# A change to a kernel

A Trainium2 kernel in Tile. Each change is traced through the code before it is run; then its result is given, and at the end why.

## The inputs

From the reference program:

~~~python
D_MODEL = 1024
BATCH = 1
SEQ = 256
DEPTH = 2
N_A_LAYERS = DEPTH // 2
N_B_LAYERS = DEPTH - N_A_LAYERS
HEAD_DIM = 64
SB_HEADS = D_MODEL // HEAD_DIM
NSA_HEADS = D_MODEL // HEAD_DIM
NSA_KV_GROUPS = 4
NSA_HPG = NSA_HEADS // NSA_KV_GROUPS
CMP_LEN = 32
CMP_STRIDE = 16
CMP_HIDDEN = 256
SEL_LEN = 64
SEL_TOPK = 16
WINDOW = 512
D_FF = 4 * D_MODEL
ROPE_THETA = 500000.0
ROT_DIM = HEAD_DIM // 4
Q_BLOCK = 128
NORM_EPS = 1e-5
NEG = -1e30
FORCED_SCORE = 1e6
kernel_name = "yoco_stickbreaking_nsa_hybrid"
_drawn_inputs = setup_inputs
def setup_inputs(seed: int = 0) -> dict:
    key = jax.random.key(seed)
    ks = jax.random.split(key, 16)
    f32 = jnp.float32
    def w(k, shape, fan_in):
        return jax.random.normal(k, shape, f32) * fan_in ** -0.5
    x = jax.random.normal(ks[0], (BATCH, SEQ, D_MODEL), f32)
    norm_gain = 1.0 + 0.02 * jax.random.normal(ks[1], (DEPTH, 2, D_MODEL), f32)
    sb_w_qkv = w(ks[2], (N_A_LAYERS, D_MODEL, 3 * SB_HEADS * HEAD_DIM), D_MODEL)
    sb_w_o = w(ks[3], (N_A_LAYERS, SB_HEADS * HEAD_DIM, D_MODEL), SB_HEADS * HEAD_DIM)
    kv_norm = 1.0 + 0.02 * jax.random.normal(ks[4], (D_MODEL,), f32)
    nsa_w_kv = w(ks[5], (D_MODEL, 3 * 2 * NSA_KV_GROUPS * HEAD_DIM), D_MODEL)
    cmp_pos = 0.1 * jax.random.normal(ks[6], (2, CMP_LEN, HEAD_DIM), f32)
    cmp_w1 = w(ks[7], (2, CMP_LEN * HEAD_DIM, CMP_HIDDEN), CMP_LEN * HEAD_DIM)
    cmp_w2 = w(ks[8], (2, CMP_HIDDEN, HEAD_DIM), CMP_HIDDEN)
    nsa_w_q = w(ks[9], (N_B_LAYERS, D_MODEL, NSA_HEADS * HEAD_DIM + 3 * NSA_HEADS), D_MODEL)
    nsa_gate_b = 0.1 * jax.random.normal(ks[10], (N_B_LAYERS, 3 * NSA_HEADS), f32)
    nsa_w_o = w(ks[11], (N_B_LAYERS, NSA_HEADS * HEAD_DIM, D_MODEL), NSA_HEADS * HEAD_DIM)
    mlp_w1 = w(ks[12], (DEPTH, D_MODEL, D_FF), D_MODEL)
    mlp_w2 = w(ks[13], (DEPTH, D_FF, D_MODEL), D_FF)
    final_norm = 1.0 + 0.02 * jax.random.normal(ks[14], (D_MODEL,), f32)
    return {"x": x, "norm_gain": norm_gain, "sb_w_qkv": sb_w_qkv, "sb_w_o": sb_w_o,
            "kv_norm": kv_norm, "nsa_w_kv": nsa_w_kv, "cmp_pos": cmp_pos, "cmp_w1": cmp_w1,
            "cmp_w2": cmp_w2, "nsa_w_q": nsa_w_q, "nsa_gate_b": nsa_gate_b, "nsa_w_o": nsa_w_o,
            "mlp_w1": mlp_w1, "mlp_w2": mlp_w2, "final_norm": final_norm}
def setup_inputs(seed=0):
    import zlib
    import numpy as np
    out = dict(_drawn_inputs(seed))
    spreads = {}
    factors = {'kv_norm': 8.0, 'cmp_pos': 3.185, 'nsa_gate_b': 6.347, 'final_norm': 2.868}
    for name, (base, spread) in spreads.items():
        noise = np.random.default_rng([zlib.crc32(name.encode()), seed]).standard_normal(out[name].shape)
        drawn = base * np.exp(spread * noise) if base else spread * noise
        out[name] = __import__('jax').numpy.asarray(drawn.astype(out[name].dtype))
    for name, factor in factors.items():
        out[name] = (out[name] * factor).astype(out[name].dtype)
    return out
~~~

## The kernel

This version passes the check below. Parts that the changes do not touch are left out, as marked.

~~~python
from contextlib import ExitStack
import concourse.bass as bass
import concourse.tile as tile
from concourse import mybir
from concourse._compat import with_exitstack
F32 = mybir.dt.float32
F32R = mybir.dt.float32r
BF16 = mybir.dt.bfloat16
AF = mybir.ActivationFunctionType
OP = mybir.AluOpType
AX = mybir.AxisListType
P = 128
D = 1024
T = 2
NK = D // P
NH = 16
DH = 64
NP = NH // 2
NG = 4
NC = 15
DFF = 4096
NFC = 16
NGN = 6
NV = 4
EPS = 1e-5
NEG = -1e30
GELU_C = 2.0 * 0.7978845608028654
FEWER = tuple(range(2, 14))
C_ID, C_CA, C_CAP, C_ANY, C_COS, C_SIN, C_BLK, C_PW, C_END = (
    0, 128, 256, 640, 642, 674, 706, 710, 711)
SEG = P + 1
ROW = 3 * SEG
INS = (
# ... lines 34 to 38 left out
NSA = (
# ... lines 40 to 54 left out
def hybrid_kernel(ctx, tc, x, xca, xcb, eye, gcols, gfin, wqk, wva, wvb, wo0, wkv, wq, wg, rot, wo1, w1, w2, cw1, cw2, cpos, gate_b, cmask, consts, out):
    nc = tc.nc
    cp = ctx.enter_context(tc.tile_pool(name="cp", bufs=1))
    wp = ctx.enter_context(tc.tile_pool(name="wp", bufs=3))
    sp = ctx.enter_context(tc.tile_pool(name="sp", bufs=2))
    ps = ctx.enter_context(tc.tile_pool(name="ps", bufs=4, space=bass.MemoryType.PSUM))
    nc.scalar.preload_act_table_set("natural_log_exp_and_others")
    def f32(a):
        return a.bitcast(F32)
    def big(shape, dt, name):
        return cp.tile(shape, dt, tag="e", name=name, bufs=3)
    def pair(shape, name):
        return cp.tile([P, 2, *shape], F32R, tag="x", name=name, bufs=2)
    def bank(name, dt=F32):
        return ps.tile([P, 512], dt, tag="a", name=name, bufs=4)
    def bank2(name):
        return ps.tile([P, 512], F32, tag="z", name=name, bufs=4)
    stream = []
    def feed(src, n, plain=False):
        stream.append((src, n, plain))
        return len(stream) - 1
    made, raws = [], {}
    ahead = [0]
    cur, at = [-1], [0, 0]
    mixed = {}
    sums = []
    def fetch():
        while ahead[0] < len(stream) and stream[ahead[0]][2]:
            ahead[0] += 1
        if ahead[0] < len(stream):
            j = ahead[0]
            src, n, _ = stream[j]
            raws[j] = big([P, n], F32, "raw") if j == NV - 1 else wp.tile([P, n], F32, tag="raw", name="raw", bufs=4)
            if j in mixed:
                nc.sync.dma_start(raws[j][:, 0:1536], src[:, 512:2048])
            elif j >= NV:
                nc.sync.dma_start(raws[j], src)
            ahead[0] += 1
    def v_load(j, a, b):
        q = 2 * j + a // D
        src = wva[4 * j + a // 512] if q < 3 else wvb[q - 3]
        nc.sync.dma_start(raws[j][:, a:b], src)
    pinned = [False]
    def dve(ins):
        if pinned[0]:
            tc.keep_in_program_order(ins)
    def cast(dh, dl, src, r):
        nc.scalar.copy(dh[:, r], src[:, r])
        dve(nc.vector.tensor_sub(dl[:, r], src[:, r], f32(dh[:, r])))
    owed = []
    def split(pin=False):
        j, c = at
        src, n, plain = stream[j]
        if plain:
            made.append([wp.tile([P, n], F32, tag=f"w{a}", name="wc", bufs=3) for a in "hl"])
            for a in range(2):
                nc.sync.dma_start(made[j][a], src[a])
            at[:] = (j + 1, 0)
            return
        if c == 0:
            made.append((wp.tile([P, n], F32R, tag="wh", name="wh", bufs=3),
                         wp.tile([P, n], F32R, tag="wl", name="wl", bufs=3)))
        if j in mixed:
            h, lo = made[j]
            raw = raws[j]
            tx, th, tl = mixed[j]
            t = tx.rearrange("p a q -> p (a q)")
            if c == 0:
                cast(h, lo, raw, slice(0, 1536))
                at[:] = (j, 1024)
            else:
                dve(nc.vector.tensor_add(tx[:, 2], tx[:, 1], raw[:, 0:512]))
                dve(nc.vector.tensor_add(tx[:, 3], tx[:, 2], raw[:, 1024:1536]))
                fetch()
                for r in (slice(0, D), slice(D, 2 * D)):
                    owed.append((th, tl, t, r))
                at[:] = (j + 1, 0)
            return
        m = n // 4 if j < 2 else n // 2
        r = slice(c, c + m)
        h, lo = made[j]
        ins = nc.scalar.copy(h[:, r], raws[j][:, r])
        if pin:
            tc.keep_in_program_order(ins)
        dve(nc.vector.tensor_sub(lo[:, r], raws[j][:, r], f32(h[:, r])))
        at[:] = (j, c + m) if c + m < n else (j + 1, 0)
        if c + m == n:
            fetch()
    def pay(k=1):
        for _ in range(min(k, len(owed))):
            cast(*owed.pop(0))
            if len(owed) % 2 == 0 and sums:
                for part in sums.pop(0)():
                    part()
    def W(i, n=None, keep=None):
        while at[0] < i or at[0] == i and n is not None and at[1] < n or at[0] == i and n is None:
            split()
        cur[0] = max(cur[0], i if keep is None else keep)
        return made[i]
    def step(k=1, end=None, pin=False):
        for _ in range(k):
            if at[0] < min(cur[0] + 3, end or len(stream)):
                split(pin)
    i_v = [feed(None, 2 * D) for j in range(NV)]
    i_qk = [feed(wqk[p], 2048) for p in range(NP)]
    i_o0 = [[feed(wo0[n, i], 2048) for n in range(2)] for i in range(2)]
    def feed_mlp(layer):
        wa, wb = [], []
        for c in range(NFC):
            wa.append(feed(w1[layer, c], 2048))
            if 0 < c < NFC - 1:
                wb.append(feed(w2[layer, c - 1], 2048))
        return wa, wb + [feed(w2[layer, c], 2048) for c in (NFC - 2, NFC - 1)]
    i_m = [feed_mlp(0)]
    i_kv, i_c, i_q, i_o1 = [{} for _ in range(3)], [{}, {}], {}, [{}, {}]
    for f, *a in NSA:
        if f == "kv":
            i_kv[a[0]][a[1]] = feed(wkv[a[0], a[1]], 2048)
        elif f == "cw" and a[1] == 0:
            i_c[a[0]] = feed(cw1[a[0]], 2048, True)
        elif f == "q" and a[1] == 0:
            i_q[a[0]] = feed(wq[a[0]], 2048)
        elif f == "o" and a[1] not in i_o1[a[0]]:
            i_o1[a[0]][a[1]] = feed(wo1[a[1], a[0]], 2048)
    i_m.append(feed_mlp(1))
    strict = [False]
    def pe(ins):
        if strict[0]:
            tc.keep_in_program_order(ins)
    def mm3(o, a, b, first, last):
        pe(nc.tensor.matmul(o, a[0], b[0], start=first, stop=False, skip_group_check=True))
        pe(nc.tensor.matmul(o, a[0], b[1], start=False, stop=False, skip_group_check=True))
        pe(nc.tensor.matmul(o, a[1], b[0], start=False, stop=last, skip_group_check=True))
    def mm(o, a, b, first, last):
        pe(nc.tensor.matmul(o, a, b, start=first, stop=last, skip_group_check=True))
    def tr(o, a):
        pe(nc.tensor.transpose(o, a, ident))
    def wide(o, a, xt, k, part, first, last):
        if part == 0:
            mm(o, a[0], xt[2][:, k, :, :], first, False)
        else:
            mm(o[:, 0:T * P], a[1], xt[0][:, k, :], False, last)
    def tok(xt, k, t):
        return xt[0][:, k, t * P:(t + 1) * P], xt[1][:, k, t * P:(t + 1) * P]
    def both(xt, k):
        return xt[0][:, k, :], xt[1][:, k, :]
    def cut(hl, a, b):
        return hl[0][:, a:b], hl[1][:, a:b]
    zero = cp.tile([P, 512], BF16, name="zero")
    nc.vector.memset(zero, 0.0)
    ident = cp.tile([P, P], F32, name="ident")
    hres = [cp.tile([P, D], F32, name=f"hres{t}") for t in range(T)]
    gc = cp.tile([P, NGN * NK], F32, name="gc")
    cst = cp.tile([P, C_END], F32, name="cst")
    cbf = cp.tile([P, 2 * P], BF16, name="cbf")
    ident_b, cam_b = cbf[:, 0:P], cbf[:, P:2 * P]
    ident_r = cp.tile([P, P], F32R, name="ident_r")
    cmb = cp.tile([P, 3 * P], BF16, name="cmb")
    npow = cst[:, C_PW:C_PW + 1]
    def var_of(parts_):
        ss = sp.tile([P, 2], F32, name="ss")
        for i, src in enumerate(parts_):
            sq = sp.tile([P, D], F32, name="sq", tag="y")
            tc.keep_in_program_order(
                nc.scalar.activation(sq[:, 0:src.shape[1]], src, AF.Square, accum_out=ss[:, i:i + 1]))
        v = sp.tile([P, 1], F32, name="v", bufs=4)
        if len(parts_) == 2:
            nc.vector.tensor_add(ss[:, 0:1], ss[:, 0:1], ss[:, 1:2])
        nc.vector.tensor_scalar(v, ss[:, 0:1], 1.0 / D, EPS, op0=OP.mult, op1=OP.add)
        return v
    def rstd_of(*parts_):
        r = sp.tile([P, 1], F32, name="r", bufs=4)
        nc.gpsimd.tensor_tensor(r, var_of(parts_), npow, op=OP.pow)
        return r
    def xt_tr(half, bk=bank2):
        pt = [bk(f"pt{b}").rearrange("p (j q) -> p j q", j=2) for b in range(2)]
        for b in range(2):
            for j in range(2):
                k = 4 * half + 2 * j + b
                for t in range(T):
                    nc.tensor.transpose(pt[b][:, j, t * P:(t + 1) * P], hres[t][:, k * P:(k + 1) * P], ident)
        return pt
    def xt_evac(pt, half, gi, xt):
        for j in range(2):
            for b in range(2):
                k = 4 * half + 2 * j + b
                g = gc[:, gi * NK + k:gi * NK + k + 1]
                nc.scalar.activation(xt[0][:, k, :], pt[b][:, j, :], AF.Copy, scale=g)
                nc.vector.scalar_tensor_tensor(xt[1][:, k, :], pt[b][:, j, :], g, f32(xt[0][:, k, :]),
                                               op0=OP.mult, op1=OP.subtract)
    def xt_tiles(tag):
        xp = cp.tile([P, NK, 2, T * P], F32R, tag="x", name=f"x{tag}", bufs=2)
        return xp[:, :, 0, :], xp[:, :, 1, :], xp
    def o_evac(oT, po, p):
        nc.scalar.copy(oT[0][:, p, :], po[:, 0:T * P])
        nc.vector.tensor_sub(oT[1][:, p, :], po[:, 0:T * P], f32(oT[0][:, p, :]))
    def res(n, t, a, r=None, c=slice(0, 512)):
        hv = hres[t][:, n * 512 + c.start:n * 512 + c.stop]
        a = a[:, c]
        if r is None:
            nc.vector.tensor_add(hv, a, hv)
        else:
            nc.vector.scalar_tensor_tensor(hv, a, r, hv, op0=OP.mult, op1=OP.add)
    def out_proj(oT, idx, hooks):
        acc = [[None, None], [None, None]]
        order = [(0, n, kk) for ks in (range(3), range(3, 4)) for n in range(2) for kk in ks]
        order += [(1, 0, 0), (1, 0, 1), (1, 0, 2), (1, 1, 0), (1, 0, 3), (1, 1, 1), (1, 1, 2), (1, 1, 3)]
        for q, (i, n, kk) in enumerate(order):
# ... lines 263 to 266 left out
            if q in (0, 2, 4, 6, 8, 10, 12, 14):
                step(pin=q >= 7)
            k = 4 * i + kk
            for t in range(T):
# ... lines 271 to 276 left out
    def mlp(layer, gi, xt, mid, late, ap):
        wa, wb = i_m[layer]
        tps = [pair([2 * D], "tp"), ap.tile([P, 2, 2 * D], F32R, name="tq", bufs=1)]
        def sum_up(i):
            j = wb[FEWER[i]]
            src = stream[j][0]
            tx = big([P, 4, 512], F32, "tx")
            parts_ = (lambda: nc.gpsimd.dma_start(tx[:, 0:2], src[:, 0:512][:, None, :].to_broadcast([P, 2, 512])),
                      lambda: nc.gpsimd.dma_start(tx[:, 0:2], src[:, 512:1536].rearrange("p (a q) -> p a q", a=2),
                                                  accum_op=OP.add))
            mixed[j] = tx, tps[i % 2][:, 0], tps[i % 2][:, 1]
            return parts_
        for c in FEWER:
            mixed[wb[c]] = None
        sums[:] = [lambda i=i: sum_up(i) for i in range(len(FEWER))]
        bank_of = {}
        last_few = FEWER[-1]
        plain = ((2, 1, 0, 512), (2, 3, 0, 1536), (4, 0, 0, 512), (4, 2, 0, 1536),
                 (5, 0, 0, 0), (5, 2, 0, 1024), (3, 4, 0, 0), (3, 5, 0, 1024))
        fewer = ((1, 1, 0, 0), (2, 3, 0, 1024), (3, 7, 0, 512), (5, 5, 1, 0),
                 (7, 4, 1, 512), (6, 6, 1, 1024), (4, 2, 1, 1536))
        def product(m, a, kind, o, hT, c, q=slice(0, 512), o_bank=None, first=False):
            w = W(wb[c])
            if kind:
                pay(len(owed))
                w = mixed[wb[c]][1:]
            if o_bank is None:
                first = m not in bank_of
                if first:
                    bank_of[m] = bank(f"acc{m}") if 2 <= m <= 5 else zs[{1: 1, 6: 3, 7: 2}[m]]
                o_bank = bank_of[m]
            mm3(o_bank[:, q], (hT[0][:, a, :], hT[1][:, a, :]), cut(w, o + q.start, o + q.stop), first,
                c == NFC - 1 or c == last_few and m in (1, 6, 7))
        def second(c, hT, part):
            ps_ = fewer if c in FEWER else plain
            for e in (ps_[:4], ps_[4:], ps_[4:6], ps_[6:])[part]:
                product(*e, hT, c)
        zs = []
        def begin(c, keep=None):
            w = W(wa[c], keep=keep)
            pu = [bank2(f"pu{f}") for f in range(2)]
            begun[c] = w, pu
            if c < 2:
                products(c, [(f, k, i) for k in range(NK // 2) for f in range(2) for i in range(2)])
        begun = {}
        parts = {}
        def products(c, ks):
            w, pu = begun[c]
            for j, (f, k, i) in enumerate(ks):
                if j % 16 == 0 and (c or j):
                    step()
                wide(pu[f], cut(w, k * 256 + f * P, k * 256 + (f + 1) * P), xt, k, i, k == 0, k == NK - 1)
                if k == NK - 1 and i:
                    evac(c, f, pu[f])
        def evac(c, f, pu):
            if c not in parts:
                parts[c] = ap.tile([P, 2, 512], F32, name="mr", bufs=1), ap.tile([P, 512], F32, name="mu")
            r, u = parts[c]
            with tc.high_priority(offset=300):
                nc.scalar.copy(r[:, f, :], pu)
            if f:
                dve(nc.vector.tensor_add(u.rearrange("p (f q) -> p f q", f=2), r[:, :, 0:256], r[:, :, 256:512]))
        def hidden(c, between=lambda i: None):
            r, u = parts.pop(c)
            few = c in FEWER
            uv = u.rearrange("p (f q) -> p f q", f=2)
            dve(nc.vector.scalar_tensor_tensor(uv, uv, 0.0, rb[:, None, :].to_broadcast([P, 2, T * P]), op0=OP.max, op1=OP.mult))
            hx = ap.tile([P, 8, P], F32, name="hx")
            nc.scalar.activation(hx[:, 0:4, :].rearrange("p a q -> p (a q)"), u, AF.Square)
            between(0)
            hh = ap.tile([P, 8, P], F32R, name="hh", bufs=3)
            hl = ap.tile([P, 8, P], F32R, name="hl", bufs=3)
            if few:
                dve(nc.vector.tensor_sub(hx[:, 4:6], hx[:, 0:1].to_broadcast([P, 2, P]), hx[:, 1:3]))
                dve(nc.vector.tensor_sub(hx[:, 6], hx[:, 5], hx[:, 1]))
                dve(nc.vector.tensor_add(hx[:, 7], hx[:, 3], hx[:, 6]))
                r = slice(1, 8)
            else:
                dve(nc.vector.tensor_sub(hx[:, 4:6], hx[:, 1:4:2], hx[:, 0:4:2]))
                r = slice(0, 6)
            nc.scalar.copy(hh[:, r], hx[:, r])
            between(1)
            dve(nc.vector.tensor_sub(hl[:, r], hx[:, r], f32(hh[:, r])))
            return hh, hl
        def fold():
            c0, c1 = slice(0, 512), slice(512, 1024)
            y = sp.tile([P, D], F32, name="fold", tag="y")
            u2, u3 = y[:, c0], y[:, c1]
            nc.scalar.copy(u2, bank_of[1])
            nc.vector.tensor_add(hres[1][:, c0], bank_of[1], hres[1][:, c0])
            nc.vector.tensor_add(u2, bank_of[6], u2)
            nc.vector.tensor_sub(u3, u2, bank_of[7])
            nc.vector.tensor_sub(hres[1][:, c1], hres[1][:, c1], u2)
            nc.vector.tensor_add(hres[0][:, c0], hres[0][:, c0], u3)
            nc.vector.tensor_sub(hres[0][:, c1], hres[0][:, c1], u3)
        begin(0)
        pt = xt_tr(1, bank)
        begin(1)
        xt_evac(pt, 1, gi, xt)
        strict[0] = True
        rest = [(f, k, i) for f in range(2) for i in range(2) for k in range(NK // 2, NK)]
        held = []
        rb = ap.tile([P, T * P], F32, name="rb", bufs=1)
        rs_ = [rstd_of(hres[t]) for t in range(T)]
        for two in zip(*[sums.pop(0)() for _ in range(3)]):
            for part in two:
                tc.keep_in_program_order(part())
        products(0, rest)
        products(1, rest[:8])
        pr = bank("pr")
        for t in range(T):
            mm(pr[:, t * P:(t + 1) * P], rs_[t].to_broadcast([P, P]), ident, t == 0, True)
        with tc.high_priority(offset=300):
            nc.scalar.copy(rb, pr[:, 0:T * P])
            first_two = [(0, hidden(0))]
        products(1, rest[8:])
        z1 = begun[1][1]
        with tc.high_priority(offset=300):
            first_two.append((1, hidden(1)))
        begin(2, wb[0])
        z0 = begun[2][1]
        zs += [z0[0], z0[1], z1[0], z1[1]]
        products(2, [(f, k, i) for f in range(2) for i in range(2) for k in range(NK)])
        prev = 2, hidden(2)
        for it in first_two:
            for i in range(2):
                step()
                second(*it, i)
        done = None
        for c in range(3, NFC):
            pinned[0] = c < NFC - 1
            pu = [zs[0], zs[2]] if c == 3 else [zs[0], zs[0]]
            keep = wb[done[0]] if done and done[0] not in FEWER else None
            begun[c] = W(wa[c], keep=keep), pu
            products(c, [(0, k, i) for i in range(2) for k in range(NK)])
            if done:
                step()
                second(*done, 1 if c < NFC - 1 else 2)
            W(wa[c])
            pay(2)
            products(c, [(1, k, i) for i in range(2) for k in range(NK)])
            if c < NFC - 1:
                W(wb[c - 1])
                prev_ = prev
                prev = c, hidden(c, lambda i: step())
                second(*prev_, 0)
                done = prev_
                if c == NFC - 2:
                    late()
            else:
                second(*done, 3)
                held.append(prev)
                prev = c, hidden(c)
                fold()
        pinned[0] = False
        held.append(prev)
        strict[0] = False
        def hook(i, t, n, q, a):
            res(n, t, a, None, q if q.start else slice(0, 512))
            if t == 0 and n == 1:
                res(1, 1, a)
            mid(i, t, n, q)
        whole = slice(0, 512)
        by_n = [(t, n, whole) for n in range(2) for t in range(T)]
        by_t = [(t, n, whole) for t in range(T) for n in range(2)][:-1] + [(1, 1, slice(0, 256)), (1, 1, slice(256, 512))]
        which = {(0, 0): plain[2:4], (0, 1): plain[4:6], (1, 0): plain[0:2], (1, 1): plain[6:8]}
        order = by_t if layer else by_n
        for t, n, q in order[:3]:
            step()
            for e in which[t, n]:
                product(*e, held[0][1], held[0][0], q)
        for i, (t, n, q) in enumerate(order):
            es = which[t, n]
            own = bank2("accq") if q.start else None
            for c, hT in held[i < 3:]:
                for e in es:
                    product(*e, hT, c, q, own if own is not None else bank_of[e[0]], own is not None and c == held[0][0] and e is es[0])
            hook(i, t, n, q, own if own is not None else bank_of[es[0][0]])
    def layer0(ap):
        warm = bank2("warm")
        for i in range(9):
            mm(warm, zero[:, 0:P], zero, True, True)
        xt = xt_tiles("a")
        v = big([P, T, D], F32, "v0")
        pv = [[bank(f"pv{t}{n}") for n in range(2)] for t in range(T)]
        def v_proj(k):
            j, kk = divmod(k, 2)
            for n in range(2):
                w = W(i_v[j], kk * D + (n + 1) * 512)
                if n == 0:
                    step(2 if k > 2 else 1, NV if k < 6 else len(stream))
                for t in range(T):
                    mm3(pv[t][n], tok(xt, k, t), cut(w, kk * D + n * 512, kk * D + (n + 1) * 512),
                        k == 0, k == NK - 1)
        xin = big([P, NK, T * P], F32, "xin")
        def x_load(k, m):
            nc.sync.dma_start(xin[:, k:k + m, :].rearrange("p k q -> p (k q)"), xca[k] if m == 1 else xcb)
        def x_cut(k, m):
            for k in range(k, k + m):
                g = gc[:, k:k + 1]
                if k == 0:
                    nc.vector.tensor_scalar(xt[0][:, k, :], xin[:, k, :], g, None, op0=OP.mult)
                else:
                    nc.scalar.activation(xt[0][:, k, :], xin[:, k, :], AF.Copy, scale=g)
                nc.vector.scalar_tensor_tensor(xt[1][:, k, :], xin[:, k, :], g, f32(xt[0][:, k, :]),
                                               op0=OP.mult, op1=OP.subtract)
        for j in range(NV):
            fetch()
        nc.scalar.dma_start(gc, gcols)
        x_load(0, 1)
# ... lines 487 to 502 left out
        craw = ap.tile([P, 3 * P], F32, name="craw", bufs=1)
# ... lines 504 to 515 left out
        go_on = ap.tile([P, 2 * ROW], BF16, name="go_on", bufs=1)
# ... lines 517 to 522 left out
        rbq = ap.tile([P, 2, T * P], F32, name="rbq", bufs=1)
        pr = bank2("pr")
        for t in range(T):
            mm(pr[:, t * P:(t + 1) * P], rstd[t].to_broadcast([P, P]), ident, t == 0, True)
        nc.vector.tensor_scalar(rbq[:, 0, :], pr[:, 0:T * P], 0.125, None, op0=OP.mult)
        nc.vector.tensor_copy(rbq[:, 1, :], pr[:, 0:T * P])
# ... lines 529 to 535 left out
        def proj(p, hooks={}):
            w = W(i_qk[p])
            qkT = ap.tile([P, 2, T * P], F32, name="qkT", bufs=3)
            for half in range(2):
                qk = bank("qk") if p else bank2("qk")
                for j in range(2 * NK):
                    if j == 0:
                        step()
                    for f in hooks.get(2 * NK * half + j, ()):
                        f()
# ... lines 546 to 548 left out
                lo = ap.tile([P, T * P], F32, name="qlo", bufs=2)
                o = qkT[:, half, :]
                with tc.high_priority(offset=300):
                    nc.scalar.copy(lo, qk[:, T * P:2 * T * P])
                    nc.vector.tensor_add(o, qk[:, 0:T * P], lo)
                    (nc.vector if half else nc.gpsimd).tensor_tensor(o, o, rbq[:, half], op=OP.mult)
            live[p] = qkT
        def scores(p):
# ... lines 557 to 559 left out
            for hd in range(2):
                r = slice(hd * DH, (hd + 1) * DH)
                mm(z[hd][:, 0:256], qT[r, P:2 * P], kT[r, :], True, False)
            for hd in range(2):
                r = slice(hd * DH, (hd + 1) * DH)
                mm(z[hd][:, 256:384], qT[r, 0:P], kT[r, 0:P], False, True)
            e = ap.tile([P, 2 * ROW], F32, name="sbe", bufs=3)
            nc.gpsimd.memset(e.rearrange("p (b c) -> p b c", b=6)[:, :, P:SEG], NEG)
# ... lines 568 to 572 left out
            s = ap.tile([P, 2 * ROW], F32, name="sbs", bufs=2)
            nc.scalar.activation(s, e, AF.Exp)
            nc.scalar.activation(s, s, AF.Ln, bias=1.0)
            nc.vector.tensor_tensor_scan(s[:, ::-1], s[:, ::-1], go_on[:, ::-1], 0.0, OP.add, OP.mult)
            nc.vector.tensor_sub(e, e, s)
            nc.scalar.activation(e, e, AF.Exp)
            live[p] = e
        def turn(p):
            e = live[p]
            at = ap.tile([P, 2, 384], F32, name="sbt")
            for hd in range(2):
                pt = bank2("pa")
                for i, b in enumerate((2, 0, 1)):
                    c = hd * ROW + b * SEG
                    nc.tensor.transpose(pt[:, i * P:(i + 1) * P], e[:, c:c + P], ident)
                with tc.high_priority(offset=300):
                    nc.scalar.copy(at[:, hd, :], pt[:, 0:384])
            live[p] = at
        def values(p):
            a = live.pop(p)
            po = bank2("po") if p >= NP - 3 else bank("po")
            for b in range(2):
                for hd in range(2):
                    r = slice(hd * DH, (hd + 1) * DH)
                    cs = slice(p * P + hd * DH, p * P + (hd + 1) * DH)
                    q = (slice(0, 256), slice(256, 384))[b]
                    mm(po[r, b * P:2 * P], v[:, b, cs], a[:, hd, q], b == 0, b == 1)
            with tc.high_priority(offset=300):
                o_evac(oT, po, p)
        do = {"S": scores, "T": turn, "V": values}
        def inside(n):
            h = {}
            for m, k, f, p in INS:
                if m == n:
                    h.setdefault(k, []).append(lambda f=f, p=p: do[f](p))
            return h
        for n in range(NP):
            proj(n, inside(n))
        xn = xt_tiles("n")
        out_proj(oT, i_o0, {**inside(NP), 15: [lambda: xt_evac(xt_tr(0), 0, 1, xn)]})
        return xn
    def nsa(xk, pt0, ap):
        gbs = ap.tile([P, 48], F32, name="gbs")
        nc.scalar.dma_start(gbs, gate_b.to_broadcast([P, 48]))
        pos = ap.tile([P, 2, 16], F32, name="pos")
        nc.scalar.dma_start(pos, cpos)
        cw2s = ap.tile([P, 2, 2, DH], F32, name="cw2s")
        nc.scalar.dma_start(cw2s, cw2)
        cs = ap.tile([P, 2, T * P], F32, name="cs")
        nc.scalar.dma_start(cs, rot)
        graw = ap.tile([P, NK, 48], F32, name="graw", tag="pT", bufs=2)
        nc.scalar.dma_start(graw, wg)
        wgp = ap.tile([P, NK, 2, 48], F32R, name="wgp", tag="pT", bufs=2)
        nc.scalar.copy(wgp[:, :, 0, :], graw)
        nc.vector.tensor_sub(wgp[:, :, 1, :], graw, f32(wgp[:, :, 0, :]))
        raw = big([P, 2, 4, T * P], F32, "kv0")
        bt0 = big([P, 16, DH], F32, "bt")
        kT = big([P, 2, 2, 2, T * P], F32, "kT")
        rb = ap.tile([P, T * P], F32, name="rb")
        vs = [ap.tile([P, 2, 256], F32, name=f"vs{t}") for t in range(T)]
# ... lines 633 to 636 left out
        def swap_halves(a, b):
            nc.sync.dma_start(b[DH:P], a[0:DH])
            nc.sync.dma_start(b[0:DH], a[DH:P])
        def kv_proj(n, i):
# ... lines 641 to 643 left out
            for kk in range(4):
                if n == 0 and i == 0 and kk == 2:
                    pts.append(xt_tr(1))
                    xt_evac(pts[1], 1, 4, xk)
                if kk % 2 == 0:
                    step()
                k = 4 * i + kk
                if n == 2:
# ... lines 652 to 654 left out
                for c in range(4):
                    o = kk * 512 + c * P
                    mm3(pk[n][c // 2][:, c % 2 * 256:c % 2 * 256 + 256], cut(w, o, o + P), both(xk, k),
                        k == 0 and c % 2 == 0, k == NK - 1)
            if n == 0 and i == 0:
                rstd.extend([rstd_of(hres[t]) for t in range(T)])
            if i == 0:
# ... lines 662 to 665 left out
        def scales():
            pr = bank2("pr")
            for t in range(T):
                mm(pr[:, t * P:(t + 1) * P], rstd[t].to_broadcast([P, P]), ident, t == 0, True)
            nc.scalar.copy(rb, pr[:, 0:T * P])
            for c in range(2):
                nc.vector.tensor_tensor(raw[:, 0, 2 * c:2 * c + 2], pk[0][c].rearrange("p (a q) -> p a q", a=2),
                                        rb[:, None, :].to_broadcast([P, 2, T * P]), op=OP.mult)
            swap_halves(raw[:, 0], raw[:, 1])
            nc.gpsimd.tensor_tensor(cs, cs, rb[:, None, :].to_broadcast([P, 2, T * P]), op=OP.mult)
        def rotate(out, src, sign, eng):
            x = ap.tile([P, 2, T * P], F32, name="qx", tag="qx", bufs=2)
            nc.vector.stream_shuffle(x, src, swap)
            eng.tensor_tensor(out, src, cs[:, 0:1, :].to_broadcast([P, 2, T * P]), op=OP.mult)
            sn = cs[:, 1:2, :].to_broadcast([P, 2, T * P])
            if sign > 0:
                nc.vector.tensor_tensor(x, x, sn, op=OP.mult)
                nc.vector.tensor_add(out, out, x)
            else:
                nc.vector.scalar_tensor_tensor(x, x, -1.0, sn, op0=OP.mult, op1=OP.mult)
                nc.vector.tensor_sub(out, x, out)
        def keys_rot(br):
            ku = ap.tile([P, 2, T * P], F32, name="ku", tag="qx", bufs=2)
            nc.scalar.copy(ku, pk[1][br].rearrange("p (a q) -> p a q", a=2))
            rotate(kT[:, 0, br], ku, 1, nc.gpsimd)
            swap_halves(kT[:, 0, br], kT[:, 1, br])
        pools = {"a": bank, "z": bank2}
        M = NG * NC
# ... lines 694 to 696 left out
        def gather(c):
            bt = bt0 if c == 0 else ap.tile([P, 16, DH], F32, name="bt", tag="pT", bufs=2)
            nc.gpsimd.memset(bt[:, :, M:DH], 0.0)
            b = bt[:, :, 0:M].rearrange("p j (g n) -> p j g n", g=NG)
            for hf in range(2):
                for par in range(2):
                    r = slice(hf * DH, (hf + 1) * DH)
                    base = raw[r, int(par != hf), 2 * c, hf:hf + 1]
                    win = bass.AP(tensor=base.tensor, offset=base.offset,
                                  ap=[list(base.ap[0]), [256, 2], [2, 16], [16, NC]])
                    pb = pos[r, c, :][:, None, :, None].to_broadcast([DH, 2, 16, NC])
                    dst = b[r, :, par::2, :].rearrange("p j g n -> p g j n")
                    nc.vector.tensor_tensor(dst, win, pb, op=OP.add)
            blk[c] = bt
        def cw_proj(c, i):
            nonlocal ph
            if c == 0 and i == 0:
                ph = bank("ph")
            w = W(i_c[c])[i]
            for jj in range(8):
                if jj % 4 == 0:
                    step()
                j, r = 8 * i + jj, slice(jj % 2 * DH, (jj % 2 + 1) * DH)
                mm(ph[r, c * 256:(c + 1) * 256], blk[c][:, j, :], w[:, jj * 256:(jj + 1) * 256], c == 0 and j < 2, j > 13)
        gates = ap.tile([P, T, 48], F32, name="gates")
        def gate_proj():
            pg = bank2("pg")
            for k in range(NK):
                mm(pg[0:96, 0:T * P], wgp[:, k].rearrange("p a c -> p (a c)"), xq[0][:, k, :], k == 0, False)
                mm(pg[0:48, 0:T * P], wgp[:, k, 0, :], xq[1][:, k, :], False, k == NK - 1)
            gT = ap.tile([96, T * P], F32, name="gT", tag="pe", bufs=6)
            nc.scalar.copy(gT, pg[0:96, 0:T * P])
            live["gT"] = gT
        def gate_turn():
            pg = bank2("pgt")
            gT = live.pop("gT")
            for t in range(T):
                pe(nc.tensor.transpose(pg[:, t * 96:(t + 1) * 96], gT[:, t * P:(t + 1) * P], ident[0:96, 0:96]))
            g2 = ap.tile([P, T, 96], F32, name="g2", tag="pe", bufs=6)
# ... lines 736 to 740 left out
            nc.scalar.activation(gates, gates, AF.Exp, scale=-1.0)
            nc.vector.tensor_scalar(gates, gates, 1.0, None, op0=OP.add)
            nc.vector.reciprocal(gates, gates)
            nc.vector.tensor_tensor(gates[:, :, 0:NH], gates[:, :, 0:NH],
# ... lines 745 to 747 left out
        def q_proj(g, half, hooks={}):
# ... lines 749 to 752 left out
            for k in range(4 * half, 4 * half + 4):
                if k % 4 == 0:
                    step()
                for f in hooks.get(k, ()):
                    f()
                for j in range(2):
                    mm3(pq[:, j * 256:(j + 1) * 256], cut(w, k * 256 + j * P, k * 256 + (j + 1) * P), both(xq, k),
                        k == 0 and j == 0, k == NK - 1)
            if half:
                pq = live.pop(("q", g)).rearrange("p (j q) -> p j q", j=2)
                nc.scalar.activation(qu[:, g], pq, AF.Copy, scale=0.125)
        def q_rot(g, eng="p"):
            rotate(qr[:, g], qu[:, g], -1, nc.gpsimd if eng == "p" else nc.vector)
        xq = xt_tiles("q")
        def tokens_q(half):
            xt_evac(pts[half], half, 2, xq)
        fold = ap.tile([P, M], F32, name="fold")
        nc.gpsimd.tensor_add(fold, ident[:, 0:M], ident[:, DH:DH + M])
        def gelu():
            hs = sp.tile([P, 512], F32, name="hs", tag="y")
            nc.scalar.copy(hs, ph)
            live["h"] = hs
        def cmp_hid(bk="a"):
            hs = live.pop("h")
            hx = pools[bk]("pht")[:, 0:4 * M]
            for j in range(4):
                mm(hx[:, j * M:(j + 1) * M], hs[:, j * P:(j + 1) * P], fold, j == 0, True)
            hu = ap.tile([P, 4 * M], F32, name="hu")
            nc.scalar.activation(hu, hx, AF.Square, scale=0.044715 ** 0.5)
            nc.vector.scalar_tensor_tensor(hu, hu, 1.0, hx, op0=OP.add, op1=OP.mult)
            nc.vector.tensor_scalar(hu, hu, -25.0, None, op0=OP.max)
            nc.scalar.activation(hu, hu, AF.Exp, scale=-GELU_C)
            nc.scalar.activation(hu, hu, AF.Ln, bias=1.0)
            nc.scalar.activation(hu, hu, AF.Exp, scale=-1.0)
            nc.vector.tensor_mul(hu, hu, hx)
            hv = sp.tile([P, 2 * NG, 4, 16], F32, name="hv", tag="y")
            nc.gpsimd.memset(hv[:, :, :, NC:16], 0.0)
            nc.scalar.copy(hv[:, :, :, 0:NC], hu[:, 2 * M:4 * M].rearrange("p (g n) -> p g n", n=NC)[:, :, None, :]
                           .to_broadcast([P, 2 * NG, 4, NC]))
            live["hid"] = hu[:, 0:2 * M].rearrange("p (e m) -> p e m", e=2), hv
        def cmp_kv():
            hidT, hv = live.pop("hid")
            pc = bank("pkc")
            for e in range(2):
                mm(pc[:, 0:M], w2d[:, e].rearrange("p a d -> p (a d)"), hidT[:, e, :], e == 0, e == 1)
            for hf in range(2):
                r = slice(hf * DH, (hf + 1) * DH)
                nc.vector.tensor_copy(kcb[r, :, 16 * hf:16 * hf + NC], pc[r, 0:M].rearrange("p (g n) -> p g n", g=NG))
            pvc = bank("pvc")
            half = [slice(g % 2 * DH, g % 2 * DH + DH) for g in range(NG)]
            for gp in range(2):
                for e in range(2):
                    for g in (2 * gp, 2 * gp + 1):
                        mm(pvc[half[g], g * DH:(g + 1) * DH], hv[:, e * NG + g].rearrange("p r n -> p (r n)"), cw2s[:, 1, e, :],
                           gp == 0 and e == 0, e == 1)
            for g in range(NG):
                nc.vector.tensor_tensor(vcb[half[g], g], pvc[half[g], g * DH:(g + 1) * DH][:, None, :].to_broadcast([DH, 4, DH]),
                                        cst[half[g], C_BLK:C_BLK + 4][:, :, None].to_broadcast([DH, 4, DH]), op=OP.mult)
        def cmp_scores(hf, bk="z"):
            pc = pools[bk]("pss")
            for i in range(4):
                p = 4 * hf + i
                mm(pc[32 * i:32 * i + 32, 0:T * P], kcb[:, p // 2, :], qu[:, p // 2, p % 2, :], True, False)
            mm(pc[:, 0:T * P], cmb[:, 0:P], cmb[:, P:3 * P], False, True)
            sT = ap.tile([P, T * P], F32, name="sT")
            nc.scalar.copy(sT, pc[:, 0:T * P])
            live["sT", hf] = sT
        def cmp_probs(hf, bk="z"):
# ... lines 821 to 826 left out
            mx = ap.tile([P, n], F32, name="cmx")
            nc.vector.tensor_reduce(mx, pv, axis=AX.X, op=OP.max)
            full = ap.tile([P, n, 16], F32, name="ce", bufs=2)
# ... lines 830 to 834 left out
            sm = ap.tile([P, n], F32, name="csm")
# ... lines 836 to 841 left out
        def cmp_tr(hf, bk="z"):
            pt = pools[bk]("pct")
            e = live.pop(("c", hf))
            for t in range(T):
                tr(pt[:, t * P:(t + 1) * P], e[:, 8 * t:8 * t + 8, :].rearrange("p h n -> p (h n)"))
            nc.scalar.copy(pcT[:, hf, :], pt[:, 0:T * P])
        kcb = ap.tile([P, NG, 32], F32, name="kcb")
        nc.gpsimd.memset(kcb, 0.0)
        w2d = ap.tile([P, 2, 2, DH], F32, name="w2d")
        nc.gpsimd.tensor_copy(w2d, cw2s[:, 0, :, None, :].to_broadcast([P, 2, 2, DH]))
        vcb = ap.tile([P, NG, 4, DH], F32, name="vcb")
        pcT = ap.tile([P, NG // 2, T * P], F32, name="pcT")
        nc.gpsimd.memset(vcb, 0.0)
        nmask = ap.tile([P, 2 * P], F32, name="nmask")
        nc.gpsimd.memset(nmask[:, 0:P], 0.0)
        nc.gpsimd.tensor_scalar(nmask[:, P:2 * P], cst[:, C_CA:C_CA + P], -1.0, None, op0=OP.mult)
        def scores(p, bks="zzzz"):
# ... lines 859 to 865 left out
            nm = ap.tile([P, 2, T, 2], F32, name="nm", bufs=2)
            rs = ap.tile([P, 2, T, 2], F32, name="rs", bufs=3)
            pes = [ap.tile([P, 768], F32, name="pe", bufs=6) for hd in range(2)]
# ... lines 869 to 878 left out
        def weights(p):
            rs, pes = live.pop(("s", p))
            nc.vector.reciprocal(rs, rs)
            gh = gates.rearrange("p t (c h) -> p h t c", c=3)[:, 2 * p:2 * p + 2, :, 1:3]
            nc.vector.tensor_tensor(rs, rs, gh, op=OP.mult)
            for t in (1, 0):
                for hd in range(2):
                    n = P * (t + 1)
                    sv = (pes[hd][:, 512:768], pes[hd][:, 0:512])[t].rearrange("p (b k) -> p b k", b=2)
                    nc.gpsimd.tensor_tensor(sv, sv, rs[:, hd, t, :][:, :, None].to_broadcast([P, 2, n]), op=OP.mult)
            live["e", p] = pes
        def turn(p, bks="aaa"):
            pes = live.pop(("e", p))
            pT = ap.tile([P, 12 * P], F32, name="pT", bufs=2)
# ... lines 893 to 924 left out
        def o_proj(i, n, kk):
            w = W(i_o1[i][n])
            if kk % 2 == 0:
                step()
            k = 4 * i + kk
            for t in range(T):
                if k == 0:
                    acc[n, t] = bank(f"acc{t}{n}")
                mm3(acc[n, t], tok(oT, k, t), cut(w, kk * 512, (kk + 1) * 512), k == 0, k == NK - 1)
        def residual(n, t):
            res(n, t, acc[n, t])
        xn = None
        def tokens_n():
            nonlocal xn
            xn = xt_tiles("n")
            xt_evac(xt_tr(0), 0, 3, xn)
# ... lines 941 to 949 left out
    def scoped(f, name, *a, bufs=2):
        with tc.tile_pool(name=name, bufs=bufs) as ap:
            return f(*a, ap)
    xn = scoped(layer0, "l0")
    nxt = []
    def to_nsa(i, *_):
        if i == 2:
            nxt.append(xt_tiles("k"))
            nxt.append(xt_tr(0))
            xt_evac(nxt[1], 0, 4, nxt[0])
    scoped(mlp, "m0", 0, 1, xn, to_nsa, lambda: None)
    xn = scoped(nsa, "l1", *nxt, bufs=1)
    ssq = [sp.tile([P, 3], F32, name=f"ssq{t}", bufs=1) for t in range(T)]
    ys = []
    def final_tiles():
        ys.append(big([P, D], F32, "gf"))
        nc.sync.dma_start(ys[0], gfin.to_broadcast([P, D]))
        for t in range(T):
            ys.append(big([P, 2, D], F32, f"ys{t}"))
    def finish(i, t, n, q):
# ... lines 970 to 982 left out
        r = sp.tile([P, 1], F32, name="r", bufs=4)
# ... lines 984 to 1012 left out
def _cmask():
    import numpy as np
    c = np.zeros((P, 3 * P), np.float32)
    n = np.arange(NC)
    c[0:NC, 0:P] = np.arange(P)[None, :] % 16 == n[:, None]
    c[0:NC, P:3 * P] = np.where(n[:, None] * 16 + 31 <= np.arange(T * P)[None, :], 0.0, NEG)
    return c
# ... lines 1020 to 1022 left out
    def cont(v):
        return np.ascontiguousarray(v)
    def blocks(w, nk, cw):
        k, n = w.shape
        return cont(w.reshape(k // (nk * P), nk, P, n // cw, cw).transpose(3, 0, 2, 1, 4)
                    .reshape(n // cw, k // (nk * P), P, nk * cw))
# ... lines 1029 to 1067 left out
def kernel(**inputs):
# ... lines 1069 to 1074 left out
    for name, a in _layout(inputs).items():
        arrays[f"in_{name}"] = a
        args.append(nc.dram_tensor(f"in_{name}", a.shape, _mybir.dt.from_np(a.dtype), kind="ExternalInput").ap())
    args.append(nc.dram_tensor("out_0", (T * P, D), F32, kind="ExternalOutput").ap())
# ... lines 1079 to 1083 left out
~~~

## The check

Each version is built for the chip and then run in the instruction-level simulator with its race detector on. The run must end, and the outputs must be finite and agree with the reference within bounds. A version can fail by a data race, a semaphore race, a deadlock, NaN or inf, wrong values, a read of memory that it has not written, or a refusal by the build. The simulator fills memory that was never written with NaN and refuses most reads of bytes that still belong to an earlier tile. Tile gives a tile its slot at its first write; tiles of one tag take their slots in the order in which the code first writes them, while other ready work may be reordered; a deadlock over slots is found when the kernel is built. The race detector takes semaphore waits and drains, with what follows from them, as order. Queue order serves between TensorE's matmuls and transposes, except in the row-tile case below; on another engine it does not order a compute instruction's write after an earlier compute instruction's read, whatever the distance. It also counts as data races, when nothing orders them, two engines on one PSUM bank and 32-partition quadrant, reads included; two matmuls from different row tiles of one tiling mode into one bank and quadrant; and two Pool instructions in which different Q7 cores both read or both write the same 16 partitions, the cores being counted from each operand's start partition. A wait on an engine's compute instruction covers its earlier compute instructions. Most reads of SBUF or PSUM bytes last written under another tensor's name are refused, padding included.

## Change 1, to the kernel above

~~~diff
--- before.py
+++ after.py
@@ -98,11 +98,14 @@
     def dve(ins):
         if pinned[0]:
             tc.keep_in_program_order(ins)
+    act = dve
     def cast(dh, dl, src, r):
-        nc.scalar.copy(dh[:, r], src[:, r])
-        dve(nc.vector.tensor_sub(dl[:, r], src[:, r], f32(dh[:, r])))
+        act(nc.scalar.copy(dh[:, r], src[:, r]))
+        return lambda: dve(nc.vector.tensor_sub(dl[:, r], src[:, r], f32(dh[:, r])))
     owed = []
     def split(pin=False):
+        begin_split(pin)()
+    def begin_split(pin=False):
         j, c = at
         src, n, plain = stream[j]
         if plain:
@@ -110,7 +113,7 @@
             for a in range(2):
                 nc.sync.dma_start(made[j][a], src[a])
             at[:] = (j + 1, 0)
-            return
+            return lambda: None
         if c == 0:
             made.append((wp.tile([P, n], F32R, tag="wh", name="wh", bufs=3),
                          wp.tile([P, n], F32R, tag="wl", name="wl", bufs=3)))
@@ -120,32 +123,39 @@
             tx, th, tl = mixed[j]
             t = tx.rearrange("p a q -> p (a q)")
             if c == 0:
-                cast(h, lo, raw, slice(0, 1536))
                 at[:] = (j, 1024)
-            else:
-                dve(nc.vector.tensor_add(tx[:, 2], tx[:, 1], raw[:, 0:512]))
-                dve(nc.vector.tensor_add(tx[:, 3], tx[:, 2], raw[:, 1024:1536]))
-                fetch()
-                for r in (slice(0, D), slice(D, 2 * D)):
-                    owed.append((th, tl, t, r))
-                at[:] = (j + 1, 0)
-            return
+                return cast(h, lo, raw, slice(0, 1536))
+            dve(nc.vector.tensor_add(tx[:, 2], tx[:, 1], raw[:, 0:512]))
+            dve(nc.vector.tensor_add(tx[:, 3], tx[:, 2], raw[:, 1024:1536]))
+            fetch()
+            for r in (slice(0, D), slice(D, 2 * D)):
+                owed.append((j, th, tl, t, r))
+            at[:] = (j + 1, 0)
+            return lambda: None
         m = n // 4 if j < 2 else n // 2
         r = slice(c, c + m)
         h, lo = made[j]
         ins = nc.scalar.copy(h[:, r], raws[j][:, r])
-        if pin:
+        if pin or pinned[0]:
             tc.keep_in_program_order(ins)
-        dve(nc.vector.tensor_sub(lo[:, r], raws[j][:, r], f32(h[:, r])))
         at[:] = (j, c + m) if c + m < n else (j + 1, 0)
-        if c + m == n:
-            fetch()
+        def rest():
+            dve(nc.vector.tensor_sub(lo[:, r], raws[j][:, r], f32(h[:, r])))
+            if c + m == n:
+                fetch()
+        return rest
+    def begin_pay():
+        low = cast(*owed.pop(0)[1:])
+        last = len(owed) % 2 == 0
+        def rest():
+            low()
+            if last and sums:
+                for part in sums.pop(0)():
+                    part()
+        return rest
     def pay(k=1):
         for _ in range(min(k, len(owed))):
-            cast(*owed.pop(0))
-            if len(owed) % 2 == 0 and sums:
-                for part in sums.pop(0)():
-                    part()
+            begin_pay()()
     def W(i, n=None, keep=None):
         while at[0] < i or at[0] == i and n is not None and at[1] < n or at[0] == i and n is None:
             split()
@@ -298,7 +308,7 @@
         def product(m, a, kind, o, hT, c, q=slice(0, 512), o_bank=None, first=False):
             w = W(wb[c])
             if kind:
-                pay(len(owed))
+                pay(sum(e[0] <= wb[c] for e in owed))
                 w = mixed[wb[c]][1:]
             if o_bank is None:
                 first = m not in bank_of
@@ -320,10 +330,10 @@
                 products(c, [(f, k, i) for k in range(NK // 2) for f in range(2) for i in range(2)])
         begun = {}
         parts = {}
-        def products(c, ks):
+        def products(c, ks, steps=True):
             w, pu = begun[c]
             for j, (f, k, i) in enumerate(ks):
-                if j % 16 == 0 and (c or j):
+                if steps and j % 16 == 0 and (c or j):
                     step()
                 wide(pu[f], cut(w, k * 256 + f * P, k * 256 + (f + 1) * P), xt, k, i, k == 0, k == NK - 1)
                 if k == NK - 1 and i:
@@ -333,17 +343,18 @@
                 parts[c] = ap.tile([P, 2, 512], F32, name="mr", bufs=1), ap.tile([P, 512], F32, name="mu")
             r, u = parts[c]
             with tc.high_priority(offset=300):
-                nc.scalar.copy(r[:, f, :], pu)
+                act(nc.scalar.copy(r[:, f, :], pu))
             if f:
                 dve(nc.vector.tensor_add(u.rearrange("p (f q) -> p f q", f=2), r[:, :, 0:256], r[:, :, 256:512]))
         def hidden(c, between=lambda i: None):
             r, u = parts.pop(c)
             few = c in FEWER
             uv = u.rearrange("p (f q) -> p f q", f=2)
+            between(0)
             dve(nc.vector.scalar_tensor_tensor(uv, uv, 0.0, rb[:, None, :].to_broadcast([P, 2, T * P]), op0=OP.max, op1=OP.mult))
             hx = ap.tile([P, 8, P], F32, name="hx")
-            nc.scalar.activation(hx[:, 0:4, :].rearrange("p a q -> p (a q)"), u, AF.Square)
-            between(0)
+            act(nc.scalar.activation(hx[:, 0:4, :].rearrange("p a q -> p (a q)"), u, AF.Square))
+            between(1)
             hh = ap.tile([P, 8, P], F32R, name="hh", bufs=3)
             hl = ap.tile([P, 8, P], F32R, name="hl", bufs=3)
             if few:
@@ -354,10 +365,33 @@
             else:
                 dve(nc.vector.tensor_sub(hx[:, 4:6], hx[:, 1:4:2], hx[:, 0:4:2]))
                 r = slice(0, 6)
-            nc.scalar.copy(hh[:, r], hx[:, r])
-            between(1)
+            act(nc.scalar.copy(hh[:, r], hx[:, r]))
+            between(2)
             dve(nc.vector.tensor_sub(hl[:, r], hx[:, r], f32(hh[:, r])))
+            between(3)
             return hh, hl
+        def between(c, low):
+            lows = [low]
+            def at_(i):
+                if i == 0:
+                    if c in FEWER:
+                        lows.append(begin_split())
+                    else:
+                        step()
+                elif i == 1:
+                    for f in lows:
+                        if f:
+                            f()
+                    lows[:] = [begin_split()] if c + 2 < NFC else []
+                elif i == 2:
+                    if c in FEWER:
+                        begin_split()
+                else:
+                    for f in lows:
+                        f()
+                    if c in FEWER:
+                        pay()
+            return at_
         def fold():
             c0, c1 = slice(0, 512), slice(512, 1024)
             y = sp.tile([P, D], F32, name="fold", tag="y")
@@ -408,19 +442,21 @@
             pu = [zs[0], zs[2]] if c == 3 else [zs[0], zs[0]]
             keep = wb[done[0]] if done and done[0] not in FEWER else None
             begun[c] = W(wa[c], keep=keep), pu
-            products(c, [(0, k, i) for i in range(2) for k in range(NK)])
+            products(c, [(0, k, i) for i in range(2) for k in range(NK)], False)
+            if c < NFC - 1:
+                W(wa[c + 1])
+                low = begin_pay() if owed else None
+            else:
+                step()
             if done:
-                step()
                 second(*done, 1 if c < NFC - 1 else 2)
             W(wa[c])
-            pay(2)
-            products(c, [(1, k, i) for i in range(2) for k in range(NK)])
+            products(c, [(1, k, i) for i in range(2) for k in range(NK)], False)
             if c < NFC - 1:
                 W(wb[c - 1])
-                prev_ = prev
-                prev = c, hidden(c, lambda i: step())
-                second(*prev_, 0)
-                done = prev_
+                second(*prev, 0)
+                done = prev
+                prev = c, hidden(c, between(c, low))
                 if c == NFC - 2:
                     late()
             else:
~~~

### Trace

**1. The diff, hunk by hunk.**
- `act = dve`; `cast` pins its ScalarE copy and returns its VectorE subtract as a closure.
- `split` becomes `begin_split(pin)()`. It touches `made[j]` (tags wh, wl, 3 slots each), `raws`, `tx` and `owed`, whose entries gain `j` in front.
- A plain split, and the second part of a mixed one, return an empty closure. A normal split returns `rest`, which holds the `lo` subtract and the fetch.
- `begin_pay` writes `th` and returns a closure that writes `tl` and may issue the `sums` DMAs.
- `product` pays only entries with `e[0] <= wb[c]`.
- `products` gains `steps`; `evac` and `hidden` pin their ScalarE work.
- `hidden` calls `between(0..3)`; the new `between(c, low)` makes the deferred calls.
- The loop over c drops most of its steps, adds `W(wa[c + 1])` and `low = begin_pay()`, and places `second(*prev, 0)` before `hidden(c, ...)`.

**2. Stream numbers.** In `feed_mlp`, counted from wa[0] = 0: wa[1]=1, wb[0]=2, wa[2]=3, wb[1]=4, wa[3]=5, wb[2]=6, wa[4]=7, wb[3]=8, wa[5]=9. In general wa[c]=2c-1 and wb[c]=2c+2 up to wb[13]=28; then wa[15]=29, wb[14]=30, wb[15]=31. `FEWER` is 2 to 13, so entries 6, 8, ..., 28 are mixed. Every entry takes two splits.

**3. State at the first loop trip.** `begin(2, wb[0])` completes entry 3 and sets cur = 2. `products(2, ...)` steps at j = 0 and 16 under `at[0] < 5`, giving at = (5,0). The steps for `first_two` item 0 do nothing. Item 1, part 0, reaches `W(wb[1])`, so cur = 4; its next step splits once, giving at = (5,1024). `owed` is empty and nothing of entry 6 has been split.

**4. Trip c = 3, up to the second products.** `W(wa[3])` completes entry 5: at = (6,0). After the first products, `W(wa[4])` runs to entry 7. Entry 6 is split twice through `split`, which calls the closures, so its `lo` is written. Its second part appends two `owed` entries: (6, ..., slice(0,1024)) and (6, ..., slice(1024,2048)). Entry 7 is completed: at = (8,0). Then `low = begin_pay() if owed else None` pops the first. It emits the copy to `th[:, 0:1024]` and keeps the subtract to `tl[:, 0:1024]` in `low`. `done` is None, so no `second` runs here.

**5. Is `low` called before `tl` is read?** After the second products comes `second(*prev, 0)` with prev = (2, ...). Part 0 is `fewer[:4]`, whose fourth element is (5, 5, 1, 0): kind 1, o = 0. In `product`, `pay(sum(e[0] <= wb[c] for e in owed))` sees one remaining entry and pays only columns 1024 to 2047. The popped entry is not in `owed`, so this count cannot finish it. `w = mixed[wb[c]][1:]` is (th, tl), and `mm3` issues `matmul(o, a[0], b[1])` with `b[1] = tl[:, 0:512]`.

`low` is held by `between(3, low)` and called at i == 1, inside `hidden(3, ...)`, which is traced afterwards. So the matmul reads `tl[:, 0:512]` with no earlier write traced. That the subtract comes later makes it a write after the read, not a producer the matmul could wait for.

**6. Who wrote those bytes before?** For b2, i = 0, so `tl = tps[0][:, 1]`, a view of `pair([2 * D], "tp")` in tag "x". That tile first receives writes from these pays: `th` columns 0 to 1023, then both halves of columns 1024 to 2047. The `tl` columns 0 to 511 have none under this name. The slot was used by the earlier `xt_tiles` tiles of the same tag, so they hold an earlier tile's bytes. No printed line initialises the tile. The read is illegal.

**7. Does the same happen on later trips?** On the intended steady trip, `pay()` at i == 3 completes columns 0 to 1023 beforehand, and `low` covers the upper half, read only by `fewer[4:]` in the next trip. The fault of step 5 therefore belongs to c = 3, where no earlier `between` has paid.

**8. The discarded closure.** `between` at i == 2 calls `begin_split()` and drops the result. Is that always a mixed second part? Before `hidden(3)`, at = (8,0). i == 0: entry 8 first part, closure kept. i == 1: `low` and that closure run, then `lows[:] = [begin_split()]` takes entry 8's second part, whose closure is empty; at = (9,0). i == 2: `begin_split()` takes the first half of entry 9, a normal entry. It emits only the `h` copy, and the closure with `lo[:, 0:1024]` is lost; at = (9,1024). Trip 4's `W(wa[5])` then performs only the second half. `made[9][1][:, 0:1024]` is never written.

**9. Is that half read?** Trip 5 runs `wide(..., cut(w, k * 256 + f * P, ...), xt, k, i, ...)` with w = made[9]. Part 1 reads `a[1]`, the `lo` tile, at columns 0 to 127 for k = 0, f = 0. That slot of tag "wl" last held entry 6. A second read of unwritten bytes follows, and at = (10,0) before `hidden(4)` repeats the pattern for entry 11.

**10. Could a slot deadlock stop the build earlier?** Tile 9 takes the slot of tile 6 in tags wh/wl. Tile 6's kind-0 reads are in `second(2, 0)`, now ahead of `hidden(3)`. The remaining `fewer[4:]` are kind 1 and read `tps`. Tile 29, begun in `hidden(13)` and completed by `W(wa[15])` at c = 14, goes over tile 26, whose pending `second(12, 1)` is likewise all kind 1. Tile 30, in `hidden(14)`, replaces 27, whose products are over. `tps[0]` is rewritten by the pay at i == 3 of `hidden(4)`, after `second(2, 1)` of trip 4. No cycle appears.

**11. New pins and operands.** The pinned ScalarE copies need `tx`, `raws`, `hx` or PSUM data produced by earlier-traced work, and the order matches. At c = 3 the pinned copy to `th[:, 0:1024]` reads `tx[:, 0:2]`, not what the two adds in front of it write. Engines and memories of the operands are unchanged, and PSUM bank use keeps its earlier tiles. No refusal follows from the printed lines.

**12. Weighing.** Two faults of one kind stand. The first met is at c = 3 of the first mlp: TensorE reads `tl[:, 0:512]` while its subtract is still held in `low`. It is certain on every schedule, since no write of those bytes under that name precedes the matmul. The lost `lo` half of wa[5] follows two trips later. The forecast is a refused read of bytes that the tile never wrote, before any output can be compared.

Verdict before the run: it reads memory that it has not written, or goes out of bounds (chance of passing: 3 in 100).

### Result

The version read memory that it had not written, or went out of bounds.

~~~text
RuntimeError: Attempt to read data for sbuf tensor tp_1155 (id: 134) accessed memory that's potentially conflicting with
  - oT_323 (line 67, id: 51)
~~~

## Trying a fix

Steps 5 and 6 found this read; by the message `tp_1155` (id 134), the tile of `tps[0]`, was read, and `oT_323` (id 51, line 67) owned the bytes before. The lower half must be paid before `second(*prev, 0)`. Steps 8 and 9 name the other fault, the dropped closure; it must be kept.

~~~diff
--- before.py
+++ after.py
@@ -386,5 +386,5 @@
                 elif i == 2:
                     if c in FEWER:
-                        begin_split()
+                        lows.append(begin_split())
                 else:
                     for f in lows:
@@ -446,4 +446,5 @@
             if c < NFC - 1:
                 W(wa[c + 1])
+                pay(len(owed) - 1)
                 low = begin_pay() if owed else None
             else:
~~~

At c = 3 two entries are owed: the lower half is now paid whole and `low` holds the upper, first read in trip 4. Later trips owe one entry, so `pay(0)` changes nothing. The kept closure writes the low half of wa[c + 2] at i == 3, behind tile 8 in tag wl. Slot reuse still follows reads traced earlier. The remaining risk is a pinned order or a race that the refused read hid. Chance of passing: 85 in 100.

The patched version passed the check.

The patched version passed, which confirms both hunks together but neither alone; it was not run on a chip. It cures the fault: both parts of columns 0 to 1023 are traced before `second(*prev, 0)`, and the other closure is kept and called at i == 3. It gives up only the deferral of a payment for the first owed item at c = 3; the upper half, which the failing version paid whole inside `product`, is now the one deferred in `low`. No other printed place needs the mend.

## Why change 1 failed

The deciding rule, from the check and the message, is that most reads of bytes that still belong to an earlier tile are refused, this matmul's among them. The dropped closure would fall under the same rule, since the slot of `made[9][1]` last held the tile of entry 6.

Before the change, each payment wrote `dh` and `dl` together, with `pay(2)` and `pay(len(owed))` ahead of the reads. On a chip (not run) the code would harm too: the subtract is traced after the matmul, so Tile gives the matmul no producer to wait for, and it multiplies old bytes.

The trace in hindsight. The forecast was right. Step 5 decided it, with step 4 supplying the popped item. Step 6 is false in "The slot was used by the earlier `xt_tiles` tiles of the same tag" as the account of whose bytes were there: the message names `oT_323` as the holder. The finding does not depend on that. The stream numbers, the split positions and the column ranges agree with the code. The first run settles the first fault only. The second, of steps 8 and 9, was not reached in that run but follows from the code. The patched version mends both and passed, so no run shows the second fault alone.

To carry over. When a helper that wrote a high and a low part together is cut so that the low write becomes a closure, check for the first trip as well as a steady one that each closure is called, and called before the first read of its columns. An item already popped from the owed list is no longer covered by the payment made before the read.
